# A change to a kernel

A Trainium2 kernel in Tile for eight cores. Each change is traced through the code before it is run; then its result is given, and at the end why.

## The inputs

From the reference program:

~~~python
D_MODEL = 2048
BATCH = 1
SEQ = 256
DEPTH = 2
N_MIXERS = 2
N_GDN_LAYERS = (DEPTH + 1) // 2
N_DSA_LAYERS = DEPTH // 2
GDN_QK_HEADS = 16
GDN_V_HEADS = 32
GDN_DK = 128
GDN_DV = 128
GDN_CONV = 4
GDN_CHUNK = 64
GDN_QK_W = GDN_QK_HEADS * GDN_DK
GDN_V_W = GDN_V_HEADS * GDN_DV
GDN_IN_W = 2 * GDN_QK_W + 2 * GDN_V_W + 2 * GDN_V_HEADS
DSA_HEADS = 16
DSA_KV_HEADS = 4
DSA_GROUP = DSA_HEADS // DSA_KV_HEADS
DSA_DH = 128
IDX_HEADS = 16
IDX_DIM = 128
TOPK_MAX = 256
Q_BLOCK = 128
DSA_IN_W = DSA_HEADS * DSA_DH + 2 * DSA_KV_HEADS * DSA_DH + IDX_HEADS * IDX_DIM + IDX_DIM + IDX_HEADS
N_BUCKETS = 32
MAX_DISTANCE = 128
D_FF = 5120
FFN_CONV = 3
PLE_DIM = 256
DN_ALPHA = (2.0 * DEPTH) ** 0.25
DN_BETA = (8.0 * DEPTH) ** -0.25
LN_EPS = 1e-5
RMS_EPS = 1e-6
kernel_name = "hybrid_gdn_dsa_convglu_deepnorm"
~~~

The reference program's inputs, by name, type and shape, before any split over the cores:

~~~text
x: bfloat16 [1, 256, 2048]
p: bfloat16 [2, 1, 256, 256]
gdn_w_in: bfloat16 [1, 2048, 12352]
gdn_conv_w: bfloat16 [1, 4, 8192]
gdn_a_log: bfloat16 [1, 32]
gdn_dt_bias: bfloat16 [1, 32]
gdn_norm_g: bfloat16 [1, 128]
gdn_w_o: bfloat16 [1, 4096, 2048]
dsa_w_in: bfloat16 [1, 2048, 5264]
dsa_kidx_ln_g: bfloat16 [1, 128]
dsa_kidx_ln_b: bfloat16 [1, 128]
dsa_w_o: bfloat16 [1, 2048, 2048]
rel_bias: bfloat16 [32, 16]
ln1_g: bfloat16 [2, 2048]
ln1_b: bfloat16 [2, 2048]
ffn_w_gate: bfloat16 [2, 2048, 5120]
ffn_w_up: bfloat16 [2, 2048, 5120]
ffn_conv_w: bfloat16 [2, 3, 5120]
ffn_w_down: bfloat16 [2, 5120, 2048]
ln2_g: bfloat16 [2, 2048]
ln2_b: bfloat16 [2, 2048]
ple_w_proj: bfloat16 [2, 256, 2048]
ple_w_gate: bfloat16 [2, 2048, 2048]
~~~

## The kernel

This version passes the check below. Parts that the changes do not touch are left out, as marked.

~~~python
import math
from contextlib import ExitStack
import ml_dtypes
import numpy as np
import concourse.bass as bass
from concourse import mybir
AF = mybir.ActivationFunctionType
ALU = mybir.AluOpType
AX = mybir.AxisListType
BF = mybir.dt.bfloat16
F32 = mybir.dt.float32
G8 = [list(range(8))]
ALPHA = (2.0 * 2) ** 0.25
LN_EPS = 1e-5
RMS_EPS = 1e-6
NEG = -1e30
def input_shard_spec():
    ax = ("core_a", "core_b", "hbm")
    return {
        "gdn_a_log": (None, ax),
        "gdn_dt_bias": (None, ax),
        "gdn_w_o": (None, None, ax),
# ... lines 23 to 31 left out
def _buckets():
    d = np.arange(256)
    df = np.maximum(d, 1).astype(np.float32)
    large = 16 + (np.log(df / np.float32(16)) / np.float32(math.log(8.0)) * np.float32(16)).astype(np.int32)
    return np.where(d < 16, d, np.minimum(large, 31))
def _consts():
# ... lines 38 to 41 left out
    for l in range(7):
        b = 1 << l
        same = (i[:, None] // (2 * b)) == (i[None, :] // (2 * b))
        levels.append(same & ((i[:, None] // b) % 2 == 1) & ((i[None, :] // b) % 2 == 0))
    triu = (i[:, None] <= i[None, :])
    blocks = [ident, anti] + levels + [triu]
    cb = np.concatenate([np.asarray(b, np.float32) for b in blocks], 1)
    e = np.zeros((36, 8, 128), np.float32)
    for h in range(4):
# ... lines 51 to 56 left out
    bf = ml_dtypes.bfloat16
    return cb.astype(bf), np.ascontiguousarray(ident.astype(np.float32)), e.reshape(36, -1), oh.astype(bf)
def kernel(tc, ins, outs):
    nc = tc.nc
    V, S, T, P = nc.vector, nc.scalar, nc.tensor, nc.gpsimd
# ... lines 62 to 66 left out
    held = []
    def wload(dst, src, depth=3, gate=None):
        i = nc.sync.dma_start(out=dst, in_=src)
        if gate is not None:
            held[:] = [gate] * depth
        if held:
            tc.add_manual_dep(i.ins, held.pop().ins.name, dep, reason="weight queue")
        elif len(queue) >= depth:
            tc.add_manual_dep(i.ins, queue[-depth].ins.name, dep, reason="weight queue")
        queue.append(i)
    with (
        tc.sbuf_pool(name="wts", bufs=1) as wp,
        tc.sbuf_pool(name="cst", bufs=1) as cp,
        tc.sbuf_pool(name="gth", bufs=1) as gp,
        tc.psum_pool(name="psA", bufs=5) as psA,
        tc.psum_pool(name="psB", bufs=2) as psB,
        tc.psum_pool(name="psS", bufs=1) as psS,
        tc.tile_pool(name="drm", bufs=1, space=bass.MemoryType.DRAM) as dp,
# ... lines 85 to 87 left out
    ):
        def pa(shape, dt=F32):
            return psA.tile(shape, dt, name="pa", tag="pa")
        def pb(shape=(128, 256), dt=F32):
            return psB.tile(list(shape), dt, name="pb", tag="pb")
        def pss(shape, dt=F32):
            return psS.tile(shape, dt, name="pss", tag="pss")
        def rsqrt(dst, src, eps):
            V.tensor_scalar(dst, src, eps, None, ALU.add)
            P.tensor_tensor(dst, dst, mhalf[:, 0:1].to_broadcast([128, dst.shape[1]]), ALU.pow)
        mhalf = cp.tile([128, 1], F32, name="mhalf")
        P.memset(mhalf[:], -0.5)
        ones = cp.tile([128, 1], BF, name="ones")
        V.memset(ones[:], 1.0)
        ones128 = cp.tile([128, 1], BF, name="ones128")
        V.memset(ones128[:], 1.0 / 128)
        expo = cp.tile([128, 2], F32, name="expo")
# ... lines 105 to 108 left out
        tp = tpool.__enter__()
        cb = cp.tile([128, 10, 128], BF, name="cb")
        cbd = nc.inline_tensor(cb_np, "cb_const")
        Q = nc.sync
        S.dma_start(out=cb[:, 0, :], in_=cbd[:, 0:128])
        al = cp.tile([4, 2], BF, name="al")
        P.dma_start(out=al[:, 0:1], in_=ins["gdn_a_log"].rearrange("o h -> h o"))
        P.dma_start(out=al[:, 1:2], in_=ins["gdn_dt_bias"].rearrange("o h -> h o"))
        xt = [gp.tile([128, 2048], BF, name=f"xt{t}", tag=f"gy{t}") for t in range(2)]
        for t in range(2):
            (Q if t == 0 else S).dma_start(out=xt[t][:], in_=ins["x"][0, t * 128:(t + 1) * 128, :])
        w_in = ins["gdn_w_in"][0]
        gin = [wp.tile([128, 16, 512], BF, name=f"gin{a}", tag=f"A{a}") for a in range(3)]
        def gin_load(c0, src, parts=2):
            o = c0 % 512
            v = src.rearrange("(k p) n -> p k n", p=128)
            st = 16 // parts
            for a in range(parts):
                wload(gin[c0 // 512][:, a * st:(a + 1) * st, o:o + 256], v[:, a * st:(a + 1) * st, :], depth=3)
        wab = tp.tile([128, 16, 64], BF, name="wab", tag="wab")
        Q.dma_start(out=wab[:], in_=w_in[:, 12288:12352].rearrange("(k p) n -> p k n", p=128))
        cw = tp.tile([4, 18, 128], BF, name="cw")
        wab2 = tp.tile([128, 16, 36], BF, name="wab2")
# ... lines 132 to 134 left out
        P.dma_start(out=cw[:, 2:4, :].rearrange("t j p -> t (j p)"), in_=gcw[:, bass.ds(pid * 256 + 2048, 256)])
        P.dma_start(out=cw[:, 0:2, :].rearrange("t j p -> t (j p)"), in_=gcw[:, bass.ds(pid * 256, 256)])
        P.dma_start(out=cw[:, 4:8, :].rearrange("t j p -> t (j p)"), in_=gcw[:, bass.ds(pid * 512 + 4096, 512)])
        idf = cp.tile([128, 128], F32, name="idf")
# ... lines 139 to 142 left out
        e36 = tp.tile([36, 8, 128], F32, name="e36")
        Q.dma_start(out=e36[:].rearrange("p a b -> p (a b)"), in_=nc.inline_tensor(e_np, "e_const")[:, :])
        gin_load(256, w_in[:, bass.ds(pid * 256, 256)])
        Q.dma_start(out=cb[:, 1:, :].rearrange("p a b -> p (a b)"), in_=cbd[:, 128:])
        ident, anti = cb[:, 0, :], cb[:, 1, :]
        triu = cb[:, 9, :]
        gin_load(512, w_in[:, bass.ds(pid * 512 + 4096, 256)])
        gin_load(768, w_in[:, bass.ds(pid * 512 + 4352, 256)])
        lnr = tp.tile([2, 4, 2, 128], BF, name="lnr")
        lnf = tp.tile([128, 128], BF, name="lnf")
# ... lines 153 to 155 left out
        mcol = cp.tile([128, 3], BF, name="mcol")
# ... lines 157 to 160 left out
        xo = tp.tile([128, 2, 256], BF, name="xo")
        Q.dma_start(out=xo[:], in_=ins["x"][0][:, bass.ds(pid * 256, 256)].rearrange("(t p) d -> p t d", p=128))
        gin_load(1280, w_in[:, bass.ds(pid * 512 + 8448, 256)])
        pr = cp.tile([128, 2, 2, 256], BF, name="pr")
        Q.dma_start(out=pr[:], in_=ins["p"].rearrange("l o (t q) d -> q l (o t) d", q=128))
        oh = cp.tile([32, 256], BF, name="oh")
        Q.dma_start(out=oh[:], in_=nc.inline_tensor(oh_np, "oh_const")[:, :])
        rb = cp.tile([32, 2], BF, name="rb")
        Q.dma_start(out=rb[:], in_=ins["rel_bias"][:, :])
        def split_load(dst, src, k, parts, gate=None):
            v = src.rearrange("(k p) n -> p k n", p=128)
            st = k // parts
            for a in range(parts):
                wload(dst[:, a * st:(a + 1) * st, :], v[:, a * st:(a + 1) * st, :], gate=gate)
                gate = None
        ple_w, ple_p, ffn_w, dn_w = {}, {}, {}, {}
        def load_ffn(l):
            ffn_w[l] = wp.tile([128, 16, 1280], BF, name=f"gu{l}", tag="B")
            for a in range(0, 16, 2):
                for nm, c in (("ffn_w_gate", 0), ("ffn_w_up", 640)):
                    v = ins[nm][l].rearrange("(k p) n -> p k n", p=128)
                    wload(ffn_w[l][:, a:a + 2, c:c + 640], v[:, a:a + 2, :], depth=2 if l else 3)
        def load_dn(l, gate=None):
            dn_w[l] = ap_.tile([128, 40, 256], BF, name=f"dn{l}", tag="C")
            split_load(dn_w[l][:], ins["ffn_w_down"][l], 40, 10 if l else 5, gate)
        load_ffn(0)
        ple_w[0] = wp.tile([128, 16, 256], BF, name="pw0", tag="pw0")
        split_load(ple_w[0][:], ins["ple_w_gate"][0], 16, 2)
        for l in range(2):
            ple_p[l] = wp.tile([128, 2, 256], BF, name=f"pp{l}", tag=f"pp{l}")
            wload(ple_p[l][:], ins["ple_w_proj"][l].rearrange("(k p) n -> p k n", p=128))
        wo0 = wp.tile([128, 32, 256], BF, name="wo0", tag="A0")
        split_load(wo0[:], ins["gdn_w_o"][0], 32, 4)
        xT = gp.tile([128, 16, 256], BF, name="xT", tag="ga")
        for t in range(2):
            for b in range(2):
                ps = pa([128, 8, 128], BF)
                for k in range(8):
                    T.transpose(ps[:, k, :], xt[t][:, (b * 8 + k) * 128:(b * 8 + k + 1) * 128], ident)
                eng = V.tensor_copy if b else S.copy
                eng(xT[:, b * 8:(b + 1) * 8, t * 128:(t + 1) * 128], ps[:])
        V.tensor_copy(wab2[:, :, 0:4], wab[:, :, bass.ds(pid * 4, 4)])
        V.tensor_copy(wab2[:, :, 32:36], wab[:, :, bass.ds(pid * 4 + 32, 4)])
        lnT = cp.tile([128, 4, 2, 2], F32, name="lnT")
        gbT = cp.tile([128, 4, 2, 16], BF, name="gbT")
        folds, dgs = {}, {}
        def fold(key, w, c0s, t, l, part, parts):
            n = len(c0s)
            if part == 0:
                folds[key] = cp.tile([128, n, 2], BF, name="sw", tag=f"sw{n}")
            lo, hi = n * part // parts, n * (part + 1) // parts
            ps = pa([128, hi - lo, 2])
            for i in range(lo, hi):
                for k in range(16):
                    T.matmul(ps[:, i - lo, :], lhsT=w[:, k, c0s[i]:c0s[i] + 128], rhs=gbT[:, t:t + 2, l, k], start=k == 0, stop=k == 15)
            S.copy(folds[key][:, lo:hi, :], ps[:])
        def fold_rows(key):
            sw = folds[key]
            n = sw.shape[1]
            rows_ = cp.tile([2, n, 128], BF, name=key, tag=f"fold{n}")
            for b in range(0, n, 5):
                m = min(5, n - b)
                tr = pa([2, m, 128], BF)
                for i in range(m):
                    T.transpose(tr[:, i, :], sw[:, b + i, :], ident)
                S.copy(rows_[:, b:b + m, :], tr[:])
            folds[key] = rows_
        def fold_ffn(l, part, parts):
            fold(f"fw{l}", ffn_w[l], [c * 640 + i * 128 for i in range(5) for c in range(2)], 0, l, part, parts)
        def fold_ple(l):
            fold(f"pw{l}", ple_w[l], [0, 128], 2, l, 0, 1)
        def fdiag(l):
            dg3 = cp.tile([128, 5, 3, 128], BF, name="dg3", tag="dg3")
            for i in range(5):
                for t in range(3):
                    if l == 0:
                        V.tensor_scalar(dg3[:, i, t, :], ident, cwT[:, 8 + 5 * l + i, t:t + 1], None, ALU.mult)
                    else:
                        S.activation(dg3[:, i, t, :], ident, AF.Copy, scale=cwT[:, 8 + 5 * l + i, t:t + 1])
            return dg3
        accs_ = {}
        def proj(c0, half=None):
            if half in (None, 0):
                accs_[c0] = pb()
            acc = accs_[c0]
            for k in range(0 if half in (None, 0) else 8, 8 if half == 0 else 16):
                T.matmul(acc[:], lhsT=gin[c0 // 512][:, k, c0 % 512:c0 % 512 + 128], rhs=xT[:, k, :], start=k == 0, stop=k == 15)
            return acc
        cwT = cp.tile([128, 18, 4], F32, name="cwT")
        diag = gp.tile([128, 8, 4, 128], BF, name="diag", tag="gx")
        def raw(c0):
            rp = tp.tile([128, 259], BF, name="rp", tag="rp", bufs=3)
            V.memset(rp[:, 0:3], 0.0)
            S.copy(rp[:, 3:259], accs_[c0][:])
            return rp
        def conv_silu(rp, ci, name):
            c = pa([128, 256])
            for t in range(4):
                T.matmul(c[:], lhsT=diag[:, ci, t, :], rhs=rp[:, t:t + 256], start=t == 0, stop=t == 3)
            th = tp.tile([128, 256], F32, name="th", tag="th", bufs=2)
            S.activation(th[:], c[:], AF.Tanh)
            s = tp.tile([128, 256], BF, name=name, tag="sl_" + name, bufs=2)
            V.scalar_tensor_tensor(s[:], th[:], 1.0, c[:], ALU.add, ALU.mult)
            return s
        kT = tp.tile([128, 2, 256], BF, name="kT")
        qT = tp.tile([128, 2, 256], BF, name="qT")
        def sum_rsqrt(sqs, wcol, eps):
            n = len(sqs)
            ss = pss([128, 2 * n])
            for i, sq in enumerate(sqs):
                for c in range(2):
                    T.matmul(ss[:, 2 * i + c:2 * i + c + 1], lhsT=sq[:, c * 128:(c + 1) * 128], rhs=wcol[:, 0:1], start=True, stop=True)
            r = tp.tile([128, 2 * n], F32, name="rn", tag="rn", bufs=3)
            rsqrt(r[:], ss[:], eps)
            return r
        def row_bcast(r):
            n = r.shape[1]
            rb_ = pa([128, n, 128])
            for c in range(n):
                T.matmul(rb_[:, c, :], lhsT=r[:, c:c + 1].to_broadcast([128, 128]), rhs=idf[:], start=True, stop=True)
            return rb_[:].rearrange("p a b -> p (a b)")
        def square(s):
            sq = tp.tile([128, 256], BF, name="sq", tag="sq", bufs=3)
            S.activation(sq[:], s[:], AF.Square)
            return sq
# ... lines 286 to 288 left out
        rows = tp.tile([36, 256], F32, name="rows")
        V.memset(rows[:], 0.0)
        alf = tp.tile([4, 3], F32, name="alf")
        V.tensor_copy(alf[:, 0:2], al[:])
        S.activation(alf[:, 2:3], alf[:, 0:1], AF.Exp)
        u = tp.tile([4, 256], F32, name="u")
        V.tensor_scalar(u[:], acc[0:4, :], alf[:, 1:2], None, ALU.add)
        ua = tp.tile([4, 256], F32, name="ua")
# ... lines 297 to 299 left out
        bt = tp.tile([4, 256], F32, name="bt")
# ... lines 301 to 305 left out
        one4 = tp.tile([4, 128], F32, name="one4")
# ... lines 307 to 312 left out
        ps = pss([128, 18 * 4], BF)
# ... lines 314 to 316 left out
        def diags(*cis):
            for ci in cis:
                for t in range(4):
                    V.tensor_scalar(diag[:, ci, t, :], ident, cwT[:, ci, t:t + 1], None, ALU.mult)
# ... lines 321 to 330 left out
        col = tp.tile([128, 2, 36], F32, name="col")
        ps = pss([128, 2, 36])
# ... lines 333 to 335 left out
        dtl = gp.tile([128, 2, 4, 128], F32, name="dtl", tag="gy1")
        eb1 = tp.tile([128, 4, 128], BF, name="eb1")
        glb = tp.tile([128, 4], F32, name="glb")
        dt = tp.tile([128, 2, 4, 128], BF, name="dt")
        db = tp.tile([128, 2, 4, 128], BF, name="db", tag="wab")
        dm = dt[:].rearrange("p n h c -> p (n h) c")
        lt = tp.tile([128, 2, 4, 128], BF, name="lt")
        X = [tp.tile([128, 4, 128], BF, name=f"x{n}") for n in range(2)]
        XT = [tp.tile([128, 4, 128], BF, name=f"xt{n}") for n in range(2)]
        def spread(o, n):
            ps = pa([128, 4, 128])
            for h in range(4):
                T.matmul(ps[:, h, :], lhsT=e36[:, o + h, :], rhs=rows[:, n * 128:(n + 1) * 128], start=True, stop=True)
            return ps
        def decay(n):
            gb = spread(0, n)
            for h in range(4):
                V.tensor_scalar(dtl[:, n, h, :], gb[:, h, :], col[:, n, h:h + 1], 0.0, ALU.subtract, ALU.min)
            S.activation(dt[:, n].rearrange("p h c -> p (h c)"), dtl[:, n].rearrange("p h c -> p (h c)"), AF.Exp)
            if n == 0:
                V.tensor_copy(glb[:], gb[:, :, 127])
            else:
                S.activation(eb1[:], gb[:], AF.Exp)
# ... lines 359 to 386 left out
        ekd = tp.tile([128, 4], F32, name="ekd")
        V.tensor_tensor(ekd[:], glb[:], col[:, 0, 0:4], ALU.subtract)
        S.activation(ekd[:], ekd[:], AF.Exp)
        ebeta = tp.tile([128, 4], F32, name="ebeta")
# ... lines 391 to 393 left out
        M = {}
        def cols(ap, b, odd):
            return ap.rearrange("p (a two b) -> p a two b", two=2, b=b)[:, :, odd, :]
        def stage_m(l, n):
            b = 1 << l
            ps = pa([128, 4, 64])
            for h in range(4):
                T.matmul(ps[:, h, :], lhsT=lt[:, n, h, :], rhs=cols(X[n][:, h, :], b, 0), start=True, stop=True)
            m = tp.tile([128, 4, 128], BF, name="m", tag=f"m{n}", bufs=2)
            P.memset(m[:], 0.0)
            V.tensor_tensor(cols(m[:].rearrange("p h c -> p (h c)"), b, 0), ps[:].rearrange("p h (a b) -> p (h a) b", b=b), mview(l, b), ALU.mult)
            M[n] = m
        def mview(l, b):
            return half_masks[:, l].rearrange("p h (a b) -> p (h a) b", b=b)
        half_masks = tp.tile([128, 7, 4, 64], BF, name="hm")
# ... lines 409 to 431 left out
        qb = gp.tile([128, 2, 2, 4, 128], BF, name="qb", tag="gy0")
# ... lines 433 to 435 left out
        def vp(h, half):
            proj(512 + h * 128, half)
            if half:
                vraw[h] = raw(512 + h * 128)
        def vfin(h):
            vs = conv_silu(vraw[h], 4 + h, "v")
            def fin():
                v_ps = pss([128, 2, 128], BF)
                for n in range(2):
                    T.transpose(v_ps[:, n, :], vs[:, n * 128:(n + 1) * 128], ident)
                for n in range(2):
                    V.tensor_scalar(bv[:, n, h, :], v_ps[:, n, :], col[:, n, 32 + h:33 + h], None, ALU.mult)
            return fin
        def zp(h, half):
            acc = proj(1024 + h * 128, half)
            if not zs_:
                zs_.append(tp.tile([128, 4, 256], BF, name="zs", tag="lnr"))
            zs = zs_[0]
            if half:
                th = tp.tile([128, 256], F32, name="thz", tag="th", bufs=2)
                S.activation(th[:], acc[:], AF.Tanh, scale=0.5)
                zh = tp.tile([128, 256], F32, name="zh", tag="cv", bufs=2)
                S.activation(zh[:], acc[:], AF.Copy, scale=mcf[:, 3:4])
                V.scalar_tensor_tensor(zs[:, h, :], th[:], 1.0, zh[:], ALU.add, ALU.mult)
        qd = tp.tile([128, 4, 128], BF, name="qd")
        ktok = tp.tile([128, 2, 128], BF, name="ktok")
        def fill_q1():
            r_q.append(sum_rsqrt([qq0, qq1], ones, RMS_EPS))
        def fill_q2():
            V.scalar_tensor_tensor(qT[:].rearrange("p g c -> p (g c)")[:, 0:256], sq0[:], 128.0 ** -0.5, rbq[0][:, 0:256], ALU.mult, ALU.mult)
            V.scalar_tensor_tensor(qT[:].rearrange("p g c -> p (g c)")[:, 256:512], sq1[:], 128.0 ** -0.5, rbq[0][:, 256:512], ALU.mult, ALU.mult)
# ... lines 467 to 482 left out
        mcf = cp.tile([128, 4], F32, name="mcf")
        V.tensor_copy(mcf[:, 0:3], mcol[:])
        V.tensor_scalar(mcf[:, 3:4], mcol[:, 2:3], 0.5, None, ALU.mult)
        xoT = cp.tile([128, 2, 256], F32, name="xoT", tag="xres", bufs=2)
        def fill_params():
            ps = pss([128, 16], BF)
            for t in range(4):
                for j in range(2):
                    o = (t * 2 + j) * 2
                    T.transpose(ps[:, o:o + 2], lnr[:, t, j, :], ident[0:2, 0:2])
            V.tensor_copy(lnT[:].rearrange("p a b c -> p (a b c)"), ps[:])
            ps = pss([128, 128], BF)
            T.transpose(ps[:], lnf[:], ident)
            V.tensor_copy(gbT[:].rearrange("p a b c -> p (a b c)"), ps[:])
        def fill_xo():
            ps = pss([128, 2, 2, 128], BF)
            for j in range(2):
                for t in range(2):
                    T.transpose(ps[:, j, t, :], xo[:, t, j * 128:(j + 1) * 128], ident)
            V.tensor_copy(xoT[:].rearrange("p j (t c) -> p j t c", t=2), ps[:])
# ... lines 503 to 531 left out
        og = [gp.tile([128, 8, 4, 128], BF, name=f"og{n}", tag="gx" if n == 0 else "ga") for n in range(2)]
        rec = {}
        def rec_u0():
            ub = tp.tile([128, 4, 4, 128], BF, name="ub", tag="e36")
            rec["ub"] = ub
            u_ps = pa([128, 4, 128])
            for h in range(4):
                T.matmul(u_ps[:, h, :], lhsT=XT[0][:, h, :], rhs=bv[:, 0, h, :], start=True, stop=True)
            V.tensor_tensor(ub[:, 0], u_ps[:], ekd[:].unsqueeze(2).to_broadcast([128, 4, 128]), ALU.mult)
            S.copy(ub[:, 1], u_ps[:])
        def rec_s():
            ub = rec["ub"]
            s_ps = pa([128, 4, 128])
            for h in range(4):
                T.matmul(s_ps[:, h, :], lhsT=ktok[:, h // 2, :], rhs=ub[:, 0, h, :], start=True, stop=True)
            S.copy(ub[:, 2], s_ps[:])
        def rec_r1():
            ub = rec["ub"]
            ks_ps = pa([128, 4, 128])
            for h in range(4):
                T.matmul(ks_ps[:, h, :], lhsT=kT[:, h // 2, 128:256], rhs=ub[:, 2, h, :], start=True, stop=True)
            r1 = gp.tile([128, 4, 128], F32, name="r1", tag="gy1")
            V.tensor_tensor(r1[:], ks_ps[:], ebeta[:].unsqueeze(2).to_broadcast([128, 4, 128]), ALU.mult)
            r1b = tp.tile([128, 4, 128], BF, name="r1b")
            V.tensor_tensor(r1b[:], bv[:, 1], r1[:], ALU.subtract)
            rec["r1b"] = r1b
        def rec_u1():
            ub, r1b = rec["ub"], rec["r1b"]
            u_ps = pa([128, 4, 128])
            for h in range(4):
                T.matmul(u_ps[:, h, :], lhsT=XT[1][:, h, :], rhs=r1b[:, h, :], start=True, stop=True)
            V.tensor_copy(ub[:, 3, 0:2, :], u_ps[:, 0:2, :])
            S.copy(ub[:, 3, 2:4, :], u_ps[:, 2:4, :])
        def rec_o(n):
            ub = rec["ub"]
            o_ps = pa([128, 4, 128])
            for h in range(4):
                if n == 0:
                    T.matmul(o_ps[:, h, :], lhsT=ub[:, 1, h, :], rhs=qk[:, 0, h, :], start=True, stop=True)
                else:
                    T.matmul(o_ps[:, h, :], lhsT=ub[:, 2, h, :], rhs=qd[:, h, :], start=True, stop=False)
                    T.matmul(o_ps[:, h, :], lhsT=ub[:, 3, h, :], rhs=qk[:, 1, h, :], start=False, stop=True)
            osq = tp.tile([128, 4, 128], BF, name="osq")
            S.activation(osq[:], o_ps[:], AF.Square)
            oz = tp.tile([128, 4, 128], F32, name="oz", tag="cw")
            V.tensor_tensor(oz[:], o_ps[:], zs_[0][:, :, n * 128:(n + 1) * 128], ALU.mult)
            rec["osq"], rec["oz"] = osq, oz
        def rec_n():
            ss = pss([128, 4])
            for h in range(4):
                T.matmul(ss[:, h:h + 1], lhsT=rec["osq"][:, h, :], rhs=ones128[:, 0:1], start=True, stop=True)
            rr = tp.tile([128, 4], F32, name="rn", tag="rn", bufs=3)
            rsqrt(rr[:], ss[:], RMS_EPS)
            rec["rn"] = rr
        def rec_send(cc, n):
            rr = row_bcast(rec["rn"])
            of = gp.tile([128, 512], BF, name="of", tag="of")
            V.tensor_tensor(of[:], rec["oz"][:].rearrange("p h c -> p (h c)"), rr, ALU.mult)
            inc = cc.remote_dma_broadcast_einops(og[n][:].rearrange("p r h c -> p r (h c)"), of[:],
                                                 remote_sem=cc.sems[n], repeat="R p f -> S p R f")
            cc.wait_inc(cc.sems[n], inc, acquire=[og[n][:]])
        LAG = 3
        i = 0
        with tc.collective(replica_groups=G8, shared_outs=[og[0][:], og[1][:]], sems=2) as cc:
            for st in range(7 + LAG):
                work = [(l, n) for l, n in ((st, 0), (st - LAG, 1)) if 0 <= l < 7]
                for l, n in work:
                    stage_m(l, n)
                if i < 16:
                    slot(i)
                    i += 1
                if st == 7:
                    rec_u0()
                elif st == 8:
                    rec_o(0)
                    rec_s()
                elif st == 9:
                    rec_r1()
                for l, n in work:
                    stage_x(l, n)
                if i < 16:
                    slot(i)
                    i += 1
                if st == 8:
                    rec_n()
                elif st == 9:
                    rec_send(cc, 0)
            dgs[0] = fdiag(0)
            fold_ffn(0, 0, 4)
            rec_u1()
            fold_ffn(0, 1, 4)
            rec_o(1)
            fold_ffn(0, 2, 4)
            rec_n()
            wo_acc = [None, None]
            def wo_gdn(t, k0, k1):
                if k0 == 0:
                    wo_acc[t] = pb([128, 2, 128])
                for k in range(k0, k1):
                    for j in range(2):
                        T.matmul(wo_acc[t][:, j, :], lhsT=wo0[:, k, j * 128:(j + 1) * 128], rhs=og[t][:, k // 4, k % 4, :],
                                 start=(k == 0 and j == 0), stop=(k == 31 and j == 1))
# ... lines 634 to 637 left out
        ds = {}
        def dload(t, c0, n, src, gate=None):
            v = src.rearrange("(k p) n -> p k n", p=128)
            for a in (0, 8):
                wload(t[:, a:a + 8, c0:c0 + n], v[:, a:a + 8, :], gate=gate)
                gate = None
        dsq = ds["q"] = wp.tile([128, 16, 512], BF, name="dsq", tag="A1")
        dload(dsq, 0, 256, dw[:, bass.ds(pid * 256 + 3072, 256)])
        dload(dsq, 256, 256, dw[:, bass.ds(pid * 256, 256)])
        def load_mid(gate):
            load_dn(0, gate)
            dsk = ds["k"] = wp.tile([128, 16, 400], BF, name="dsk", tag="A2")
            dso = ds["o"] = wp.tile([128, 16, 512], BF, name="dso", tag="A0")
            dload(dsk, 0, 144, dw[:, 5120:5264])
            dload(dsk, 144, 128, dw[:, bass.ds((pid // 2) * 128 + 2560, 128)])
            dload(dsk, 272, 128, dw[:, bass.ds((pid // 2) * 128 + 2048, 128)])
            dload(dso, 0, 256, ins["dsa_w_o"][0])
            dload(dso, 256, 256, ins["ple_w_gate"][1])
            ple_w[1] = dso[:, :, 256:512]
        tpool.__exit__(None, None, None)
        ap_ = stack.enter_context(tc.sbuf_pool(name="act", bufs=1))
        def hs(t):
            return slice(t * 128, (t + 1) * 128)
        def bcast(cc, sem, dst, src):
            inc = cc.remote_dma_broadcast_einops(dst, src, remote_sem=cc.sems[sem], repeat="R p f -> S p R f")
            cc.wait_inc(cc.sems[sem], inc, acquire=[dst])
        pTs = {}
        def pp_turn(l):
            pT = pTs[l] = ap_.tile([128, 2, 256], BF, name="pT", tag="pT")
            ps = pss([128, 2, 2, 128], BF)
            for k in range(2):
                for t in range(2):
                    T.transpose(ps[:, k, t, :], pr[:, l, t, k * 128:(k + 1) * 128], ident)
            S.copy(pT[:].rearrange("p k (t c) -> p k t c", t=2), ps[:])
        def pp_proj(l):
            pp = ap_.tile([128, 2, 256], F32, name="pp", tag="pp")
            ps = pss([128, 2, 256])
            for j in range(2):
                for k in range(2):
                    T.matmul(ps[:, j, :], lhsT=ple_p[l][:, k, j * 128:(j + 1) * 128], rhs=pTs[l][:, k, :], start=k == 0, stop=k == 1)
            S.activation(pp[:], ps[:], AF.Copy, scale=0.5)
            return pp
        def gcol(t, l, j):
            return lnT[:, t, j, l:l + 1]
        def new_y():
            yg = [gp.tile([128, 8, 256], BF, name=f"yg{t}", tag=f"gy{t}") for t in range(2)]
            sg = [gp.tile([128, 8, 2], F32, name=f"sg{t}", tag=f"sg{t}") for t in range(2)]
            return yg, sg, [None, None]
        def residual_send(cc, sem, t, acc, xres, tg, l, ys3):
            yg, sg, yv = ys3
            y = ap_.tile([128, 2, 128], F32, name="y", tag="y", bufs=2)
            yv[t] = y
            V.scalar_tensor_tensor(y[:], xres[:, :, hs(t)], ALPHA, acc[:], ALU.mult, ALU.add)
            ys = ap_.tile([128, 2, 128], BF, name="ys", tag="ys", bufs=2)
            V.tensor_scalar(ys[:, 0, :], y[:, 0, :], gcol(tg, l, 0), None, ALU.mult)
            V.tensor_scalar(ys[:, 1, :], y[:, 1, :], gcol(tg, l, 1), None, ALU.mult)
            bcast(cc, sem, yg[t][:], ys[:].rearrange("p j c -> p (j c)"))
            ysq = ap_.tile([128, 2, 128], BF, name="ysq", tag="ysq", bufs=2)
            S.activation(ysq[:], y[:], AF.Square)
            ybf = ap_.tile([128, 2, 128], BF, name="ybf", tag="ybf", bufs=2)
            S.copy(ybf[:], y[:])
            def stats():
                ps = pss([128, 2])
                for si, src in enumerate((ybf, ysq)):
                    for j in range(2):
                        T.matmul(ps[:, si:si + 1], lhsT=src[:, j, :], rhs=ones[:, 0:1], start=j == 0, stop=j == 1)
                stt = ap_.tile([128, 2], F32, name="stt", tag="stt", bufs=2)
                V.tensor_copy(stt[:], ps[:])
                bcast(cc, sem + 1, sg[t][:], stt[:])
            return stats
        def ln_cols(sg):
            red = ap_.tile([128, 2], F32, name="red", tag="red", bufs=2)
            V.tensor_reduce(red[:], sg[:].rearrange("p r f -> p f r"), AX.X, ALU.add)
            c4 = ap_.tile([128, 4], F32, name="c4", tag="c4", bufs=2)
            ex = ap_.tile([128, 2], F32, name="ex", tag="ex", bufs=2)
            V.tensor_scalar(c4[:, 0:1], red[:, 0:1], -1.0 / 2048, None, ALU.mult)
            V.tensor_scalar(ex[:, 0:1], red[:, 1:2], 1.0 / 2048, LN_EPS, ALU.mult, ALU.add)
            V.scalar_tensor_tensor(ex[:, 0:1], c4[:, 0:1], c4[:, 0:1], ex[:, 0:1], ALU.mult, ALU.subtract)
            V.tensor_scalar(ex[:, 1:2], ex[:, 0:1], -1.0, LN_EPS, ALU.mult, ALU.max)
            P.tensor_tensor(c4[:, 1:3], ex[:, 1:2].to_broadcast([128, 2]), expo[:], ALU.pow)
            P.tensor_tensor(c4[:, 3:4], c4[:, 0:1], c4[:, 2:3], ALU.mult)
            return c4
        def ln_rows(c4):
            ps = pss([128, 3, 128])
            T.matmul(ps[0:2, 2, :], lhsT=c4[:, 0:2], rhs=idf[:], start=True, stop=True)
            for c in range(2):
                T.matmul(ps[:, c, :], lhsT=c4[:, 2 + c:3 + c].to_broadcast([128, 128]), rhs=idf[:], start=True, stop=True)
            srow = ap_.tile([2, 128], BF, name="srow", tag="srow", bufs=2)
            S.copy(srow[:], ps[0:2, 2, :])
            bc = ap_.tile([128, 2, 128], F32, name="bc", tag="bc", bufs=2)
            S.copy(bc[:], ps[:, 0:2, :])
            return bc, srow
        def ln_scale(y, bc):
            t = ap_.tile([128, 2, 128], F32, name="lt_", tag="t1", bufs=3)
            V.tensor_tensor(t[:], y[:], bc[:, 0:1, :].to_broadcast([128, 2, 128]), ALU.mult)
            V.tensor_tensor(t[:], t[:], bc[:, 1:2, :].to_broadcast([128, 2, 128]), ALU.add)
            return t
        def ln_apply(y, bc, tg, l, dst):
            t = ln_scale(y, bc)
            for j in range(2):
                S.activation(dst[:, j, :], t[:, j, :], AF.Identity, scale=gcol(tg, l, j), bias=gcol(tg + 1, l, j))
        def ffn(l, ys3, dg3, c40, hooks):
            yg, sg, yv = ys3
            w, rows_ = ffn_w[l], folds[f"fw{l}"]
            gu = ap_.tile([128, 5, 2, 258], BF, name="gu", tag="G")
            V.memset(gu[:, :, 0, 0:2], 0.0)
            x1 = cp.tile([128, 2, 256], F32, name="x1", tag="xres", bufs=2)
            acc, ln, hst, ready, link = {}, {}, {}, [], {}
            c41 = []
            def mm(t, i):
                a = acc[t, i] = pa([128, 2, 128])
                for c in range(2):
                    for k in range(16):
                        m = T.matmul(a[:, c, :], lhsT=w[:, k, c * 640 + i * 128:c * 640 + (i + 1) * 128],
                                 rhs=yg[t][:, k // 2, (k % 2) * 128:(k % 2 + 1) * 128], start=(k == 0 and c == 0), stop=False)
                return m
            def rank(t, i):
                a, (bc, srow) = acc[t, i], ln[t]
                for c in range(2):
                    T.matmul(a[:, c, :], lhsT=rows_[:, 2 * i + c, :], rhs=srow[:], start=False, stop=c == 1)
                V.tensor_tensor(gu[:, i, :, 2 + 128 * t:130 + 128 * t], a[:], bc[:, 0:1, :].to_broadcast([128, 2, 128]), ALU.mult)
            def conv(t, i):
# ... lines 760 to 762 left out
                th = ap_.tile([128, 128], F32, name="thf", tag="thf", bufs=2)
                S.activation(th[:], c[:], AF.Tanh)
                sl = ap_.tile([128, 128], BF, name="sl", tag="sl", bufs=2)
                V.scalar_tensor_tensor(sl[:], th[:], 1.0, c[:], ALU.add, ALU.mult)
                if i % 2 == 0:
                    hst[t] = ap_.tile([128, 2, 128], BF, name="h", tag="h", bufs=4)
# ... lines 769 to 773 left out
            def flush():
                while link and ready:
                    t, a, h = ready.pop(0)
                    bcast(link["cc"], 3 * t + a, link["hg"][t][a], h)
            def down(t, i0, i1):
                if i0 == 0:
                    acc["d", t] = pb([128, 2, 128])
                d = acc["d", t]
                for i in range(i0, i1):
                    src = link["hg"][t][i // 2]
                    o = (i % 2) * 128
                    for j in range(2):
                        for r in range(8):
                            T.matmul(d[:, j, :], lhsT=dn_w[l][:, 5 * r + i, j * 128:(j + 1) * 128], rhs=src[:, r, o:o + 128],
                                     start=(i == 0 and j == 0 and r == 0), stop=(i == 4 and j == 1 and r == 7))
            def after(i):
                if i in hooks:
                    hooks[i]()
# ... lines 792 to 817 left out
            def rest():
                ga = gp.tile([128, 2, 5120], BF, name="hg", tag="ga")
# ... lines 820 to 849 left out
        def layer(l, rest, final=False):
# ... lines 851 to 855 left out
            xg = gp.tile([128, 2, 8, 256], BF, name="xg", tag="gx")
            x2 = cp.tile([128, 2, 256], F32, name="x2", tag="xres", bufs=2)
            x3 = None
            pw = ple_w[l]
            with tc.collective(replica_groups=G8, shared_outs=[yg[0][:], yg[1][:], sg[0][:], sg[1][:], xg[:, 0], xg[:, 1]], sems=6) as cc:
# ... lines 861 to 873 left out
                def pmm(t, lo, hi):
                    if lo == 0:
                        pacc[t] = pa([128, 2, 128])
                    for k in range(lo, hi):
                        for o in range(2):
                            T.matmul(pacc[t][:, o, :], lhsT=pw[:, k, o * 128:(o + 1) * 128],
                                     rhs=yg[t][:, k // 2, (k % 2) * 128:(k % 2 + 1) * 128], start=(k == 0 and o == 0), stop=False)
                def gate(t, bc, srow):
                    for o in range(2):
                        T.matmul(pacc[t][:, o, :], lhsT=rows_[:, o, :], rhs=srow[:], start=False, stop=o == 1)
                    t1 = ap_.tile([128, 2, 128], F32, name="t1p", tag="t1", bufs=3)
                    V.tensor_tensor(t1[:], pacc[t][:], bc[:, 0:1, :].to_broadcast([128, 2, 128]), ALU.mult)
                    ths[t] = t1
                    S.activation(t1[:], t1[:], AF.Tanh, scale=0.5)
                def affine(t, bc):
                    lt = ln_scale(yv[t], bc)
                    V.tensor_scalar(x2[:, 0, hs(t)], lt[:, 0, :], gcol(2, l, 0), gcol(3, l, 0), ALU.mult, ALU.add)
                    S.activation(x2[:, 1, hs(t)], lt[:, 1, :], AF.Identity, scale=gcol(2, l, 1), bias=gcol(3, l, 1))
                def out_sum(t):
                    th = ths[t]
                    V.scalar_tensor_tensor(th[:], th[:], 1.0, pp[:, :, hs(t)], ALU.add, ALU.mult)
                    xb = xbs[t] = ap_.tile([128, 2, 128], BF, name="xb", tag="xb", bufs=2)
                    V.tensor_tensor(xb[:], th[:], x2[:, :, hs(t)], ALU.add)
                    if not final:
                        bcast(cc, 4 + t, xg[:, t], xb[:].rearrange("p j c -> p (j c)"))
                        P.tensor_tensor(x3[:, :, hs(t)], th[:], x2[:, :, hs(t)], ALU.add)
                def emit(t):
                    ps = pss([128, 2, 128], BF)
                    for o in range(2):
                        T.transpose(ps[:, o, :], xbs[t][:, o, :], ident)
                    ft = ap_.tile([128, 2, 128], BF, name="ft", tag="ys", bufs=2)
                    V.tensor_copy(ft[:], ps[:])
                    bcast(cc, 4 + t, xg[:, t], ft[:].rearrange("p j c -> p (j c)"))
                    (nc.sync if t else nc.scalar).dma_start(out=out[0, hs(t), :], in_=xg[:, t].rearrange("p r f -> p (r f)"))
                if not final:
                    x3 = cp.tile([128, 2, 256], F32, name="x3", tag="xres", bufs=2)
# ... lines 910 to 926 left out
            return xg, x3
        def wo_half(cc, sem, t, w, kt, src, xres, l, ys3, mid=None):
            acc = pb([128, 2, 128])
            for k in range(kt):
                for j in range(2):
                    T.matmul(acc[:, j, :], lhsT=w[:, k, j * 128:(j + 1) * 128], rhs=src(t, k),
                             start=(k == 0 and j == 0), stop=(k == kt - 1 and j == 1))
                if mid and k == 12:
                    mid()
            return residual_send(cc, sem, t, acc, xres, 0, l, ys3)
        order.enter_context(tc.manual_schedule(engines={mybir.EngineType.DVE, mybir.EngineType.Activation, mybir.EngineType.Pool}))
        cm = ap_.tile([128, 256], F32, name="cm")
        P.memset(cm[:], 0.0)
        P.affine_select(cm[:, 128:256], cm[:, 128:256], [[-1, 128]], ALU.is_ge, NEG, base=0, channel_multiplier=1)
        ys3 = new_y()
        with tc.collective(replica_groups=G8, shared_outs=[ys3[0][0][:], ys3[0][1][:], ys3[1][0][:], ys3[1][1][:]], sems=4) as cc:
# ... lines 943 to 950 left out
            r2 = ap_.tile([2, 384], BF, name="r2")
            V.memset(r2[:, 256:384], NEG)
            V.tensor_copy(r2[:, 0:256], ps[:])
            r2d = dp.tile([2, 384], BF, name="r2d")
            nc.sync.dma_start(out=r2d[:, :], in_=r2[:])
            hk = ap_.tile([128, 2, 256], BF, name="hk")
# ... lines 957 to 963 left out
        ys3 = new_y()
        dg = gp.tile([128, 10240], BF, name="dg", tag="ga")
        ogd = [dg[:, 2048 * t:2048 * (t + 1)].rearrange("p (r f) -> p r f", r=8) for t in range(2)]
        scg = [dg[:, 4096:6144].bitcast(F32).rearrange("p (r c) -> p r c", r=8),
               dg[:, 6144:10240].bitcast(F32).rearrange("p (r c) -> p r c", r=8)]
# ... lines 969 to 971 left out
        ):
            sp = ap_
            dsq, dsk, dso = ds["q"], ds["k"], ds["o"]
            big = ap_.tile([128, 1290], F32, name="big", tag="G")
            vtok = sp.tile([128, 2, 128], BF, name="vtok")
            kiT = sp.tile([128, 256], BF, name="kiT")
            kTd = sp.tile([128, 256], BF, name="kTd")
            qTd = sp.tile([128, 2, 2, 128], BF, name="qTd")
            lg = {}
            def xk(t, k):
                return xg[:, t, k // 2, (k % 2) * 128:(k % 2 + 1) * 128]
            def project(t, mid=None, mid2=None):
# ... lines 984 to 988 left out
                wi = sp.tile([128, 2], F32, name="wi", tag="wi", bufs=2)
                V.tensor_copy(wi[:], kv[:, bass.ds(pid * 2 + 128, 2)])
                bs = sp.tile([128, 6], F32, name="bs", tag="bs", bufs=2)
                V.bn_stats(bs[:], kv[:, 0:128])
                ba = sp.tile([128, 2], F32, name="ba", tag="ba", bufs=2)
                V.bn_aggr(ba[:], bs[:])
                rsqrt(ba[:, 1:2], ba[:, 1:2], LN_EPS)
                if t == 1:
                    topk(0, 0, 1)
                kin = sp.tile([128, 128], BF, name="kin", tag="kin")
                V.tensor_scalar(kin[:], kv[:, 0:128], ba[:, 0:1], ba[:, 1:2], ALU.subtract, ALU.mult)
                S.copy(vtok[:, t, :], kv[:, 144:272])
                if mid:
                    mid()
                qi = pa([128, 2, 128])
                for h in range(2):
                    for k in range(16):
                        T.matmul(qi[:, h, :], lhsT=dsq[:, k, h * 128:(h + 1) * 128], rhs=xk(t, k), start=k == 0, stop=k == 15)
                qiT = sp.tile([128, 2, 128], BF, name="qiT", tag="qiT")
                S.copy(qiT[:], qi[:])
                kp = pb([128, 128])
                def kmm():
                    for k in range(16):
                        T.matmul(kp[:], lhsT=dsk[:, k, 272:400], rhs=xk(t, k), start=k == 0, stop=k == 15)
# ... lines 1013 to 1015 left out
                T.transpose(ps[:], kin[:], ident)
                V.tensor_scalar(kiT[:, hs(t)], ps[:], mcf[:, 0:1], mcf[:, 1:2], ALU.mult, ALU.add)
                if mid2:
                    mid2()
# ... lines 1020 to 1023 left out
                def qmm(h):
                    for k in range(16):
                        T.matmul(qp[:, h, :], lhsT=dsq[:, k, 256 + h * 128:384 + h * 128], rhs=xk(t, k), start=k == 0, stop=k == 15)
                ps2 = pa([128, 2, n])
                for h in range(2):
                    T.matmul(ps2[:, h, :], lhsT=qiT[:, h, :], rhs=kiT[:, 0:n], start=True, stop=True)
                rl = big[:, 0:2 * n].rearrange("p (h c) -> p h c", h=2)
                S.activation(rl, ps2[:], AF.Relu)
                def score():
                    sc = sp.tile([128, 256], F32, name="sc", tag="sc", bufs=2)
                    V.scalar_tensor_tensor(sc[:, 0:n], rl[:, 0, :], wi[:, 0:1], cm[:, 256 - n:256], ALU.mult, ALU.add)
                    V.scalar_tensor_tensor(sc[:, 0:n], rl[:, 1, :], wi[:, 1:2], sc[:, 0:n], ALU.mult, ALU.add)
                    bcast(cc, t, scg[t], sc[:, 0:n])
                if t == 0:
                    score()
# ... lines 1039 to 1041 left out
                S.activation(qTd[:, t], qp[:], AF.Copy, scale=128.0 ** -0.5)
                return m if t == 0 else score
            def logits(t):
                n = 128 * (t + 1)
                lg[t] = pa([128, 2, n])
                for h in range(2):
                    T.matmul(lg[t][:, h, :], lhsT=qTd[:, t, h, :], rhs=kTd[:, 0:n], start=h == 0, stop=False)
                    T.matmul(lg[t][:, h, :], lhsT=anti, rhs=hk[:, h, 256 - n:256], start=False, stop=False)
            mks = {}
            def topk(t, i0, i1):
                n = 128 * (t + 1)
                if t not in mks:
                    wk = mks[t] = sp.tile([128, 256], F32, name="wk", tag="t1", bufs=3)
                    if t == 0:
                        V.tensor_reduce(wk[:, 0:n], scg[t].rearrange("p r f -> p f r"), AX.X, ALU.add)
                    else:
                        a = scg[1][:, :, 128:256]
                        P.tensor_tensor(a[:, 0:4], a[:, 0:4], a[:, 4:8], ALU.add)
                        P.tensor_tensor(a[:, 0:2], a[:, 0:2], a[:, 2:4], ALU.add)
                        P.tensor_tensor(wk[:, 128:256], a[:, 0], a[:, 1], ALU.add)
                        V.tensor_reduce(wk[:, 0:128], scg[1][:, :, 0:128].rearrange("p r f -> p f r"), AX.X, ALU.add)
                wk = mks[t]
                for i in range(i0, i1):
                    m8 = sp.tile([128, 8], F32, name="m8", tag="m8", bufs=2)
                    V.max(m8[:], wk[:, 0:n])
                    V.match_replace(wk[:, 0:n], m8[:], wk[:, 0:n], -3e38)
                if i1 == 8:
                    mk = sp.tile([128, 256], BF, name="mk", tag="mk", bufs=2)
                    V.tensor_scalar(mk[:, 0:n], wk[:, 0:n], -2e38, NEG, ALU.is_gt, ALU.mult)
                    mks[t] = mk
            pns, pts = {}, {}
            def softmax(t, mid=None):
                n = 128 * (t + 1)
                for h in range(2):
                    T.matmul(lg[t][:, h, :], lhsT=ident, rhs=mks[t][:, 0:n], start=False, stop=h == 1)
                mx = sp.tile([128, 2], F32, name="mx", tag="mx", bufs=2)
                V.tensor_reduce(mx[:], lg[t][:], AX.X, ALU.max, negate=True)
                pe = big[:, 512:512 + 2 * n].rearrange("p (h c) -> p h c", h=2)
                sm = sp.tile([128, 2], F32, name="sm", tag="sm", bufs=2)
                for h in range(2):
                    S.activation(pe[:, h, :], lg[t][:, h, :], AF.Exp, bias=mx[:, h:h + 1], accum_out=sm[:, h:h + 1])
                if mid:
                    mid()
                V.reciprocal(sm[:], sm[:])
                pn = pns[t] = sp.tile([128, 2, 256], BF, name="pn", tag="pT")
                for h in range(2):
                    V.tensor_scalar(pn[:, h, 0:n], pe[:, h, :], sm[:, h:h + 1], None, ALU.mult)
            def turn(t):
                pt_ps = pss([128, 2, t + 1, 128], BF)
                for h in range(2):
                    for b in range(t + 1):
                        T.transpose(pt_ps[:, h, b, :], pns[t][:, h, b * 128:(b + 1) * 128], ident)
                pt = pts[t] = sp.tile([128, 2, 2, 128], BF, name="pt", tag="pt")
                V.tensor_copy(pt[:, :, 0:t + 1, :], pt_ps[:])
            def attend(t):
                oT = pa([128, 2, 128])
                for h in range(2):
                    for b in range(t + 1):
                        T.matmul(oT[:, h, :], lhsT=vtok[:, b, :], rhs=pts[t][:, h, b, :], start=b == 0, stop=b == t)
                ob = sp.tile([128, 2, 128], BF, name="ob", tag="ob", bufs=2)
                S.copy(ob[:], oT[:])
                bcast(cc, 2 + t, ogd[t], ob[:].rearrange("p h c -> p (h c)"))
            m = project(0)
            load_dn(1, m)
            score_b = project(1, lambda: topk(0, 1, 2), lambda: topk(0, 2, 8))
            logits(0)
            logits(1)
            pp_turn(1)
            fold_ffn(1, 0, 4)
            pps[1] = pp_proj(1)
            fold_ffn(1, 1, 4)
            softmax(0, score_b)
            fold_ffn(1, 2, 4)
            turn(0)
            attend(0)
            topk(1, 0, 4)
            fold_ffn(1, 3, 4)
            fold_rows("fw1")
            src = lambda t, k: ogd[t][:, k // 2, (k % 2) * 128:(k % 2 + 1) * 128]
            st0 = wo_half(cc, 4, 0, dso, 16, src, x3, 1, ys3)
            topk(1, 4, 5)
            st0()
            topk(1, 5, 7)
            topk(1, 7, 8)
            st = {}
            softmax(1, lambda: st.update(c=ln_cols(ys3[1][0])))
            def wo_b():
                st[1] = wo_half(cc, 6, 1, dso, 16, src, x3, 1, ys3)
            rest = ffn(1, ys3, dgs[1], st["c"], {-1: lambda: turn(1), 0: lambda: attend(1), 3: wo_b, 4: lambda: st[1]()})
        layer(1, rest, final=True)
~~~

## The check

Each version is built for the chip and then run in the instruction-level simulator with its race detector on. The run must end, and the outputs must be finite and agree with the reference within bounds. A version can fail by a data race, a semaphore race, a deadlock, NaN or inf, wrong values, a read of memory that it has not written, or a refusal by the build. The simulator fills memory that was never written with NaN and refuses most reads of bytes that still belong to an earlier tile. Tile gives a tile its slot at its first write; tiles of one tag take their slots in the order in which the code first writes them, while other ready work may be reordered; a deadlock over slots is found when the kernel is built.

## Change 1, to the kernel above

~~~diff
--- before.py
+++ after.py
@@ -92,6 +92,11 @@
             return psB.tile(list(shape), dt, name="pb", tag="pb")
         def pss(shape, dt=F32):
             return psS.tile(shape, dt, name="pss", tag="pss")
+        def warm(n, src=None):
+            src = cb[:, 1:5, :] if src is None else src
+            ps = pa([128, 512])
+            for _ in range(n):
+                T.matmul(ps[:], lhsT=src[:, 0, :], rhs=src.rearrange("p a b -> p (a b)"), start=True, stop=True)
         def rsqrt(dst, src, eps):
             V.tensor_scalar(dst, src, eps, None, ALU.add)
             P.tensor_tensor(dst, dst, mhalf[:, 0:1].to_broadcast([128, dst.shape[1]]), ALU.pow)
@@ -192,6 +197,9 @@
         wo0 = wp.tile([128, 32, 256], BF, name="wo0", tag="A0")
         split_load(wo0[:], ins["gdn_w_o"][0], 32, 4)
         xT = gp.tile([128, 16, 256], BF, name="xT", tag="ga")
+        zero = tp.tile([128, 4, 128], BF, name="zero", tag="cv", bufs=2)
+        V.memset(zero[:], 0.0)
+        warm(8, zero[:])
         for t in range(2):
             for b in range(2):
                 ps = pa([128, 8, 128], BF)
@@ -619,10 +627,13 @@
             dgs[0] = fdiag(0)
             fold_ffn(0, 0, 4)
             rec_u1()
+            warm(3)
             fold_ffn(0, 1, 4)
             rec_o(1)
+            warm(3)
             fold_ffn(0, 2, 4)
             rec_n()
+            warm(3)
             wo_acc = [None, None]
             def wo_gdn(t, k0, k1):
                 if k0 == 0:
@@ -1055,11 +1066,11 @@
                     if t == 0:
                         V.tensor_reduce(wk[:, 0:n], scg[t].rearrange("p r f -> p f r"), AX.X, ALU.add)
                     else:
-                        a = scg[1][:, :, 128:256]
+                        a = scg[1][:, :, 176:256]
                         P.tensor_tensor(a[:, 0:4], a[:, 0:4], a[:, 4:8], ALU.add)
                         P.tensor_tensor(a[:, 0:2], a[:, 0:2], a[:, 2:4], ALU.add)
-                        P.tensor_tensor(wk[:, 128:256], a[:, 0], a[:, 1], ALU.add)
-                        V.tensor_reduce(wk[:, 0:128], scg[1][:, :, 0:128].rearrange("p r f -> p f r"), AX.X, ALU.add)
+                        P.tensor_tensor(wk[:, 176:256], a[:, 0], a[:, 1], ALU.add)
+                        V.tensor_reduce(wk[:, 0:176], scg[1][:, :, 0:176].rearrange("p r f -> p f r"), AX.X, ALU.add)
                 wk = mks[t]
                 for i in range(i0, i1):
                     m8 = sp.tile([128, 8], F32, name="m8", tag="m8", bufs=2)
@@ -1070,7 +1081,7 @@
                     V.tensor_scalar(mk[:, 0:n], wk[:, 0:n], -2e38, NEG, ALU.is_gt, ALU.mult)
                     mks[t] = mk
             pns, pts = {}, {}
-            def softmax(t, mid=None):
+            def softmax(t):
                 n = 128 * (t + 1)
                 for h in range(2):
                     T.matmul(lg[t][:, h, :], lhsT=ident, rhs=mks[t][:, 0:n], start=False, stop=h == 1)
@@ -1080,8 +1091,6 @@
                 sm = sp.tile([128, 2], F32, name="sm", tag="sm", bufs=2)
                 for h in range(2):
                     S.activation(pe[:, h, :], lg[t][:, h, :], AF.Exp, bias=mx[:, h:h + 1], accum_out=sm[:, h:h + 1])
-                if mid:
-                    mid()
                 V.reciprocal(sm[:], sm[:])
                 pn = pns[t] = sp.tile([128, 2, 256], BF, name="pn", tag="pT")
                 for h in range(2):
@@ -1103,29 +1112,39 @@
                 bcast(cc, 2 + t, ogd[t], ob[:].rearrange("p h c -> p (h c)"))
             m = project(0)
             load_dn(1, m)
-            score_b = project(1, lambda: topk(0, 1, 2), lambda: topk(0, 2, 8))
+            score_b = project(1, lambda: topk(0, 1, 2), lambda: topk(0, 2, 6))
+            score_b()
+            topk(0, 6, 8)
             logits(0)
             logits(1)
             pp_turn(1)
             fold_ffn(1, 0, 4)
             pps[1] = pp_proj(1)
             fold_ffn(1, 1, 4)
-            softmax(0, score_b)
+            warm(3)
+            softmax(0)
+            warm(2)
+            turn(0)
+            warm(2)
+            attend(0)
+            topk(1, 0, 3)
             fold_ffn(1, 2, 4)
-            turn(0)
-            attend(0)
-            topk(1, 0, 4)
+            warm(2)
             fold_ffn(1, 3, 4)
             fold_rows("fw1")
+            warm(2)
             src = lambda t, k: ogd[t][:, k // 2, (k % 2) * 128:(k % 2 + 1) * 128]
             st0 = wo_half(cc, 4, 0, dso, 16, src, x3, 1, ys3)
-            topk(1, 4, 5)
+            warm(4)
+            topk(1, 3, 4)
             st0()
-            topk(1, 5, 7)
+            topk(1, 4, 7)
+            warm(6)
+            c40 = ln_cols(ys3[1][0])
             topk(1, 7, 8)
             st = {}
-            softmax(1, lambda: st.update(c=ln_cols(ys3[1][0])))
             def wo_b():
                 st[1] = wo_half(cc, 6, 1, dso, 16, src, x3, 1, ys3)
-            rest = ffn(1, ys3, dgs[1], st["c"], {-1: lambda: turn(1), 0: lambda: attend(1), 3: wo_b, 4: lambda: st[1]()})
+            rest = ffn(1, ys3, dgs[1], c40, {-1: lambda: softmax(1), 0: lambda: turn(1), 1: lambda: attend(1), 3: wo_b,
+                                             4: lambda: st[1]()})
         layer(1, rest, final=True)
~~~

### Trace

1. The diff, hunk by hunk.
   - `warm(n, src)` is new. It takes one `pa` tile `[128, 512]` F32 and issues n start/stop matmuls; the default operand is `cb[:, 1:5, :]`.
   - `zero` is new in `tp`, tag `cv`, `bufs=2`, `[128, 4, 128]` BF. It is memset by DVE, then `warm(8, zero[:])` runs before the x transposes.
   - Three `warm(3)` calls go between `rec_u1`, `rec_o(1)`, `rec_n` and the fold parts.
   - The `topk(1)` split moves from column 128 to 176, in `scg[1]` and `wk`.
   - `softmax` loses `mid`.
   - The tail: `topk(0)` becomes rounds 0-1, 1-2, 2-6, 6-8. `score_b()` is called directly. `topk(1)` becomes 0-3, 3-4, 4-7, 7-8. More `warm` calls are added, and `c40 = ln_cols(...)` stands before the last `topk`. `softmax(1)` moves into ffn hook -1, `turn(1)` to hook 0 and `attend(1)` to hook 1.

2. `warm` operands. `src[:, 0, :]` is 128 partitions by 128 columns, BF. The moving operand is 4 x 128 = 512 columns, BF. The output is 512 x 4 = 2048 bytes, exactly one PSUM bank, which the Trainium skill gives as the limit for one matmul. Every matmul has `start=True`, so nothing accumulates on old bits. Nobody reads `ps`, so its slot is free once the last matmul ends. The operands are legal.

3. Who writes the operands? `V.memset(zero[:], 0.0)` covers all 1024 bytes per partition before `warm(8, zero[:])`. For the default, `Q.dma_start(out=cb[:, 1:, :]...` fills blocks 1 to 9 well before the first `warm(3)`, and Tile tracks that write. The tag `cv` already holds `zh`, `[128, 256]` F32, also 1024 bytes, with 2 slots, so the tag does not grow for it. No unwritten byte is read.

4. The column split. `a = scg[1][:, :, 176:256]` is 80 wide. Pool folds 8 to 4 to 2 rows, then writes `wk[:, 176:256]`, also 80. DVE reduces `0:176` into `wk[:, 0:176]`. 176 + 80 = 256, so `V.max` over `n = 256` reads only written columns. Pool's in-place writes start at column 176 and DVE's read stops at 175, so the two are disjoint. Closed by the numbers.

5. Round counts. For t=0 the ranges 0-1, 1-2, 2-6, 6-8 give eight rounds, and `i1 == 8` is met by `topk(0, 6, 8)`, before `softmax(0)` reads `mks[0]`. For t=1 the ranges 0-3, 3-4, 4-7, 7-8 also give eight, with `mk` made by `topk(1, 7, 8)`, before ffn starts. Both masks exist when used.

6. `score_b()` called early. It reads `rl`, which is `big[:, 0:512]`, plus `wi` and `cm`, then sends to `scg[1]`. All three are written in `project(1)`. `sc` has two slots and this is its second tile. The send is issued before any `topk(1)` read on every core, so no cross-core cycle arises from it.

7. `c40` before `topk(1, 7, 8)`. `ln_cols(ys3[1][0])` reads `sg[0]`, which is sent by `st0()`. That call stands above, and its DVE copy `stt` is earlier in DVE order. This is sound, and `ffn` receives the same kind of tile as before.

8. The move of `softmax(1)` into the hook. Which tiles stay alive longer? First `lg[1]`, a `pa` slot of 5: the point in `ffn` where hook -1 runs is in left-out lines, so the count of live accumulators there cannot be formed. Second `pn`, tag `pT`: `pns[0]` is consumed by `turn(0)` long before, so that slot is free. Third `pe`, which is a view of `big`.

9. Does `big` conflict with anything in ffn? `big = ap_.tile([128, 1290], F32, name="big", tag="G")` is 1290 x 4 = 5160 bytes. In ffn, `gu = ap_.tile([128, 5, 2, 258], BF, name="gu", tag="G")` is 5 x 2 x 258 x 2 = 5160 bytes under the same tag. The pool is `tc.sbuf_pool(name="act", bufs=1)`, so tag `G` has one slot. Thus `gu` takes the slot only when every accessor of `big` is done.

10. Accessors of `big` after the change. `softmax(1)` does `pe = big[:, 512:512 + 2 * n]`, with n = 256, columns 512 to 1023. ACT writes it with the two Exps, and DVE reads it in `V.tensor_scalar(pn[:, h, 0:n], pe[:, h, :], ...)`. In the old code all of these stood before the call `ffn(1, ...)`. In the new code they stand in hook -1, inside ffn.

11. The first write of `gu` is the second statement on it: `V.memset(gu[:, :, 0, 0:2], 0.0)`, printed directly at the top of ffn. The hooks run only through `after(i)`, which is defined further down, so no hook can have run by then. In DVE program order the sequence is: `gu` memset, ..., `mx` reduce of softmax(1), reciprocal, two `pn` multiplies that read `big`.

12. Could the memset simply be delayed until `softmax(1)` is through? The line `order.enter_context(tc.manual_schedule(engines={...DVE, ...Activation, ...Pool}))` keeps DVE in the written order, and it is entered before layer 0. No printed line ends it before this call. DVE executes its queue strictly in order by the Trainium skill, so an instruction behind the memset cannot pass it.

13. The cycle, followed through. The `gu` memset waits for slot `G`. The slot waits for the release of `big`, which depends on the two `pn` multiplies. Those multiplies are on DVE behind the memset. None can start, on any core and whatever the timing. This is a slot deadlock, found while the schedule is built.

14. Did layer 0 hide the same pattern? There `gu` is the holder of `G` and `big` comes later, after ffn(0) is finished; `big` is first written in `project(0)`. No overlap there, and in the old layer 1 the last `big` read preceded the memset. Only the moved softmax creates the overlap.

15. Weighing. The warm matmuls, the split column and the round counts hold. The `pa` occupancy in ffn stays open because of left-out lines, but it would also be a slot matter. The certain fault is tag `G`: `big` is still needed by `softmax(1)` after `gu` has asked for its only slot on an in-order DVE. The forecast is a deadlock at build; the small doubt is whether left-out lines end the manual order early.

Verdict before the run: it deadlocks (chance of passing: 5 in 100).

### Result

The version deadlocked.

~~~text
concourse.bass_interp.DeadlockException: Deadlock detected!
Tile gu_3363 (needed by I-3364, InstMemset from kernel.py::754) is waiting for a slot of tag 'G' of pool 'act' (bufs=1); all of that tag's slots are held by big_2712.
If the tiles on a line above must be live at the same time, raise bufs= for their tag or give some of them another tag.
Core 0, ins I-3402, InstTensorReduce from kernel.py::1089 deadlocked waiting for instruction I-3364, InstMemset from kernel.py::754 to start in instruction I-3402
Core 0, ins I-3404, InstActivation from kernel.py::1093 deadlocked waiting for instruction I-3402, InstTensorReduce from kernel.py::1089 to complete in instruction I-3404
Core 0, ins I-3405, InstActivation from kernel.py::1093 deadlocked waiting for instruction I-3402, InstTensorReduce from kernel.py::1089 to complete in instruction I-3405
Core 0, ins I-3405, InstActivation from kernel.py::1093 deadlocked waiting for instruction I-3404, InstActivation from kernel.py::1093 to start in instruction I-3405
Core 0, ins I-3406, InstReciprocal from kernel.py::1094 deadlocked waiting for instruction I-3405, InstActivation from kernel.py::1093 to complete in instruction I-3406
Core 0, ins I-3406, InstReciprocal from kernel.py::1094 deadlocked waiting for instruction I-3404, InstActivation from kernel.py::1093 to complete in instruction I-3406
Core 0, ins I-3406, InstReciprocal from kernel.py::1094 deadlocked waiting for instruction I-3402, InstTensorReduce from kernel.py::1089 to start in instruction I-3406
Core 0, ins I-3408, InstTensorScalarPtr from kernel.py::1097 deadlocked waiting for instruction I-3404, InstActivation from kernel.py::1093 to complete in instruction I-3408
Core 0, ins I-3408, InstTensorScalarPtr from kernel.py::1097 deadlocked waiting for instruction I-3406, InstReciprocal from kernel.py::1094 to complete in instruction I-3408
Core 0, ins I-3409, InstTensorScalarPtr from concourse/ker
~~~

## Trying a fix

Steps 9 to 13 found this fault. The message names `gu_3363` waiting for `big_2712`, the only holder of tag `G` in pool `act`. The memset I-3364 holds up the reduce I-3402 of `softmax(1)`, and the `pn` multiplies I-3408 and I-3409 follow; the last line is cut. `pe` for t=1 needs storage outside `big`.

~~~diff
--- before.py
+++ after.py
@@ -1088,12 +1088,12 @@
                 mx = sp.tile([128, 2], F32, name="mx", tag="mx", bufs=2)
                 V.tensor_reduce(mx[:], lg[t][:], AX.X, ALU.max, negate=True)
-                pe = big[:, 512:512 + 2 * n].rearrange("p (h c) -> p h c", h=2)
+                pe = [sp.tile([128, 256], F32, name="sc", tag="sc", bufs=2) if t else big[:, 512 + h * n:512 + (h + 1) * n] for h in range(2)]
                 sm = sp.tile([128, 2], F32, name="sm", tag="sm", bufs=2)
                 for h in range(2):
-                    S.activation(pe[:, h, :], lg[t][:, h, :], AF.Exp, bias=mx[:, h:h + 1], accum_out=sm[:, h:h + 1])
+                    S.activation(pe[h][:, 0:n], lg[t][:, h, :], AF.Exp, bias=mx[:, h:h + 1], accum_out=sm[:, h:h + 1])
                 V.reciprocal(sm[:], sm[:])
                 pn = pns[t] = sp.tile([128, 2, 256], BF, name="pn", tag="pT")
                 for h in range(2):
-                    V.tensor_scalar(pn[:, h, 0:n], pe[:, h, :], sm[:, h:h + 1], None, ALU.mult)
+                    V.tensor_scalar(pn[:, h, 0:n], pe[h][:, 0:n], sm[:, h:h + 1], None, ALU.mult)
             def turn(t):
                 pt_ps = pss([128, 2, t + 1, 128], BF)
~~~

The last reader of `big` becomes `softmax(0)`, ahead of the `gu` memset on DVE. The two exponent tiles of t=1 take the two `sc` slots, whose score sends are issued long before; tag `sc` keeps its 2 x 1024 bytes per partition. `lg[1]` still holds one of five `pa` slots inside `ffn`. Only 37 instruction numbers lie between memset and reduce, so likely one accumulator is open there. The left-out schedule keeps some doubt. Chance of passing: 87 in 100.

The patched version passed the check.

The pass confirms that, with `pe` of t=1 in two `sc` tiles, the cycle over tag `G` is gone and no second fault shows in the check; the patched version was not run on a chip. The patch cures the fault and keeps the hooks of change 1. Its cost is that those two tiles wait until the score sends have read their slots. That one accumulator is open at the hook was a guess at left-out lines, marked as likely.

## Why change 1 failed

The rule comes from the code and is confirmed by the message: tiles of one tag in a pool with `bufs=1` share one slot if they pass no `bufs=` of their own, and a tile gets it only when every access of the holder is done. Where the next tile's first write is on an engine held to written order, no access of the holder may therefore be written behind it on that engine, or wait for an instruction that is. Before change 1, `softmax(1)` stood ahead of the `ffn` call, so every use of `big` preceded the memset.

On a chip. The build stops while the instructions are being ordered, so no program exists and nothing reaches a chip.

The trace in hindsight. Steps 9 to 13 decided the case, and they hold.

Step 6 is false in "All three are written in `project(1)`": `rl` and `wi` are, but `cm` is written by Pool, with `P.memset(cm[:], 0.0)` and `P.affine_select`, well above `project`. It is still written before `score_b()` reads it, so the step's conclusion stands.

Step 11 takes the hook order partly from `after(i)`; the calls to it are left out. The deadlock settles that, and also the doubt in step 15 about the manual order ending early. The `pa` occupancy left open in step 8 is settled by the patched version, which builds and passes with the hooks in place.

To carry over. When work is moved into a hook that runs inside a later function, list every tile that work still touches and check whether that function, before the hook, first writes another tile that needs the slot of one of them. If that write is on an engine held to written order and the moved work has an access of the held tile behind it on that engine, or one that waits for an instruction behind it, neither can start.
